# A change to a kernel

A Trainium2 kernel in raw Bass. Each change is traced through the code before it is run; then its result is given, and at the end why.

## The inputs

From the reference program:

~~~python
D_MODEL = 1024
BATCH = 1
SEQ = 256
DEPTH = 2
GRID_W = 64
CTX_LEN = 256
N_MIXERS = 2
EXPAND = 2
D_INNER = EXPAND * D_MODEL
HG_HEAD_DIM = 128
HG_HEADS = D_INNER // HG_HEAD_DIM
HG_CHUNK = 32
N_HG_LAYERS = (DEPTH + 1) // 2
MLA_NOPE_DIM = 128
MLA_ROPE_DIM = 64
MLA_V_DIM = 128
MLA_HEADS = D_INNER // MLA_V_DIM
MLA_Q_RANK = D_MODEL // 4
MLA_KV_RANK = D_MODEL // 8
MLA_SCALE = (MLA_NOPE_DIM + MLA_ROPE_DIM) ** -0.5
N_MLA_LAYERS = DEPTH // 2
ROPE_THETA = 10000.0
ROPE_AXIS_DIM = MLA_ROPE_DIM // 2
Q_BLOCK = 128
NORM_EPS = 1e-6
N_Q_HEADS = 8
N_KV_HEADS = 2
HEAD_DIM = 64
Q_PER_KV = N_Q_HEADS // N_KV_HEADS
ATTN_WIDTH = N_Q_HEADS * HEAD_DIM
KV_WIDTH = N_KV_HEADS * HEAD_DIM
WINDOW = 128
BLOCK = 128
ROPE_BASE = 10000.0
POOL_GROUPS = 4
POOL_GROUP_DIM = 64
POOL_WIDTH = POOL_GROUPS * POOL_GROUP_DIM
POOL_WINDOWS = (2, 4, 8, 16)
FOURIER_GROUPS = 4
FOURIER_GROUP_DIM = 64
FOURIER_WIDTH = FOURIER_GROUPS * FOURIER_GROUP_DIM
N_BRANCHES = 3
D_FF = 2816
def setup_inputs(seed=0):
    out = dict(first_inputs(seed))
    for name, value in second_inputs(seed + 1).items():
        if name != "x":
            out[name + "_2"] = value
    return out
def setup_inputs(seed=0):
    import zlib
    import numpy as np
    out = dict(_drawn_inputs(seed))
    spreads = {}
    factors = {'mla_qa_norm': 2.774,
     'ctx_2': 4.292,
     'norm_mix_2': 8.0,
     'norm_ffn_2': 8.0,
     'attn_sink_2': 8.0,
     'pool_scale_2': 8.0}
    for name, (base, spread) in spreads.items():
        noise = np.random.default_rng([zlib.crc32(name.encode()), seed]).standard_normal(out[name].shape)
        drawn = base * np.exp(spread * noise) if base else spread * noise
        out[name] = __import__('jax').numpy.asarray(drawn.astype(out[name].dtype))
    for name, factor in factors.items():
        out[name] = (out[name] * factor).astype(out[name].dtype)
    return out
~~~

## The kernel

This version passes the check below. Parts that the changes do not touch are left out, as marked.

~~~python
import concourse.bass as bass
from concourse import mybir
from contextlib import ExitStack, contextmanager
import numpy as np
D = 1024
KT = D // 128
CTX = 256
LAT = 256
T = CTX + LAT
NG = T // 128
EPS = 1e-6
HG_HEADS = 16
# ... lines 13 to 17 left out
QB_W = 192
# ... lines 19 to 22 left out
D_FF = 2816
FT = D_FF // 128
# ... lines 25 to 31 left out
def raised(n):
    return n + 1
class Steps:
    def __init__(self, eng, sem):
        self.eng, self.sem, self.n = eng, sem, 0
# ... lines 37 to 41 left out
    def link(self, ins):
        self.mark(ins)
        self.settle()
# ... lines 45 to 78 left out
    def wait_loaded(self, eng, name, j, turn):
        s = self.stages[name]
        eng.wait_ge(self.loaded[j], s["loads"][j] + 16 * s["parts"][j] * (turn + 1))
# ... lines 82 to 94 left out
def build(nc, w, const, out):
    F32, I32 = mybir.dt.float32, mybir.dt.int32
    ALU, ACT, AX = mybir.AluOpType, mybir.ActivationFunctionType, mybir.AxisListType.X
    V, S, PE = nc.vector, nc.scalar, nc.tensor
    ctx = ExitStack()
    with ctx:
        def sb(name, words, dt=F32):
            return ctx.enter_context(nc.sbuf_tensor(name, [128, words], dt))[:, :]
        def sem(name):
            return ctx.enter_context(nc.semaphore(name))
        ps = ctx.enter_context(nc.psum_tensor("ps", [128, 8, 512], F32))[:, :, :]
        STAT = 7
        def view(ap, *dims, at=0):
            return bass.AP(ap.tensor, ap.offset + at, [list(ap.ap[0])] + [list(d) for d in dims])
        xT = sb("xT", KT * T).rearrange("p (k t) -> p k t", k=KT)
        hT = sb("hT", KT * T).rearrange("p (k t) -> p k t", k=KT)
        ring_mem = sb("ring_mem", Ring.WORDS)
        ident = sb("ident", 128)
        ones = sb("ones1024", 128)
        VEC = 520
        vecs = sb("vecs", VEC)
        COND, PRE, POST, MIX, FFN, FINAL, OG, QAG, KVG, PSC, ADAB, MODB, CONV = (
# ... lines 117 to 120 left out
        mod_b = [sb(f"mod_b{i}", 96).rearrange("p (m c) -> p m c", c=2) for i in range(2)]
        coef = sb("coef", 16).rearrange("p (m c) -> p m c", c=2)
        rstd = sb("rstd", T)
        root = sb("root", T)
        sink = sb("sink", 16)
        ARENA = 29100
        arena = sb("arena", ARENA)
# ... lines 128 to 135 left out
        at = Place()
# ... lines 137 to 139 left out
        at = Place()
# ... lines 141 to 157 left out
        at = Place()
# ... lines 159 to 173 left out
        at = Place()
        brT = at(8 * T).rearrange("p (k t) -> p k t", k=8)
        yT = at(8 * T).rearrange("p (k t) -> p k t", k=8)
# ... lines 177 to 199 left out
        brg = at(3 * T).rearrange("p (b t) -> p b t", b=3)
        ctx2_in = view(pooled, (D, 2), (1, D))
        at = Place()
# ... lines 203 to 209 stand in the diff
        dve_step, act_step, pool_step = sem("dve_step"), sem("act_step"), sem("pool_step")
        vec_turned, vec_ready, x_turned, x_copied = sem("vec_turned"), sem("vec_ready"), sem("x_turned"), sem("x_copied")
        rows_kept, mod_turned, coef_ready = sem("rows_kept"), sem("mod_turned"), sem("coef_ready")
        mod_loaded, mod_used = sem("mod_loaded"), sem("mod_used")
        ada1_loaded, ada1_summed = [sem(f"ada1_loaded{j}") for j in range(4)], sem("ada1_summed")
        sig_c, sil_ready = sem("sig_c"), sem("sil_ready")
        mod_ready = sem("mod_ready")
        squared, stat_summed, root_ready, normed, h_ready = (
            sem("squared"), sem("stat_summed"), sem("root_ready"), sem("normed"), sem("h_ready"))
        proj_full, act_freed, dve_freed, sig_ready = sem("proj_full"), sem("act_freed"), sem("dve_freed"), sem("sig_ready")
        kc_ready = sem("kc_ready")
        unpacked, moved, lv_full, lv_free, merged = (
            sem("unpacked"), sem("moved"), sem("lv_full"), sem("lv_free"), sem("merged"))
        kt_full, kt_free, st_full, st_ready, o_full, o_squared, ms_full, rt_ready, o_ready = (
            sem("kt_full"), sem("kt_free"), sem("st_full"), sem("st_ready"), sem("o_full"), sem("o_squared"),
            sem("ms_full"), sem("rt_ready"), sem("o_ready"))
        y_kept, x_added = sem("y_kept"), sem("x_added")
        mp_full, mp_act_kept, mp_dve_kept, rot_full, z_signed, z_kept = (
            sem("mp_full"), sem("mp_act_kept"), sem("mp_dve_kept"), sem("rot_full"), sem("z_signed"), sem("z_kept"))
        s_full, s_max, s_exp, p_ready, pt_full, pt_kept, pv_full, pv_kept = (
            sem("s_full"), sem("s_max"), sem("s_exp"), sem("p_ready"), sem("pt_full"), sem("pt_kept"), sem("pv_full"),
            sem("pv_kept"))
        in_full, in_act_kept, in_dve_kept, qj_ready, k_turned = (
            sem("in_full"), sem("in_act_kept"), sem("in_dve_kept"), sem("qj_ready"), sem("k_turned"))
        br_full, br_act_kept, br_dve_kept = sem("br_full"), sem("br_act_kept"), sem("br_dve_kept")
# ... lines 235 to 241 stand in the diff
        ring.stage("hg_out", 4, 2048, 2, [1] * 4)
        ring.stage("mla_a", 2, 2048, 1, [1, 2])
        ring.stage("mla_z", 4, 2048, 2, [1] * 4)
        ring.stage("mla_b", 2, 1280, PAIRS // 2, [5, 5])
        ring.stage("mla_out", 4, 2048, 2, [1] * 4)
        for l in range(2):
            ring.stage(f"in{l}", 5, 2048, 1, [1, 4, 4, 1, 1])
            ring.stage(f"merge{l}", 4, 2048, 4, [1, 1, 1, 4])
            ring.stage(f"out{l}", 4, 2048, 1, [1] * 4)
# ... lines 251 to 264 stand in the diff
            between()
# ... lines 266 to 288 stand in the diff
                return ("ada_w", 0, 2) if s == 0 else ("ada_w", 1, 0)
            if isinstance(i, int) and i == PAIRS - 1:
                return ("ada_w", 1, 1 + s)
# ... lines 292 to 296 left out
        def mod_keep_scalar(act, number, bank, full, count):
# ... lines 298 to 300 left out
            S.activation(mod_rows, bank[:, 0:256], ACT.Copy).then_inc(rows_kept, 1)
# ... lines 302 to 306 left out
        def mod_add_vector(dve, number, bank, dst, group, bias):
            dve.wait_ge(mod_turned, number + 1)
            V.tensor_tensor(view(dst, (4, 4), (2, 2), (1, 2), at=group * 16), view(bank, (32, 4), (128, 2), (1, 2), at=256),
                            view(vecs, (2, 4), (1, 2), (0, 2), at=group * 8 + bias), ALU.add).then_inc(mod_ready, 1)
        def mod_half_tensor(pe, bank, cond, half, wm):
            for k in range(half * 4, half * 4 + 4):
                for c in range(4):
                    mm = PE.matmul(bank[c * 32:c * 32 + 32, 0:256], sil_cols[:, cond * 16 + 2 * k:cond * 16 + 2 * k + 32],
                                   wm[:, k % 4, c * 256:c * 256 + 256], start=k == 0, stop=k == 7)
            return mm
# ... lines 317 to 330 stand in the diff
        VROWS = (112, 48, 96, 88, 88, 88)
        conv = w["conv_w_2"].rearrange("l c (k p) -> (l c k) p", p=128)
        VSRC = [((0, 0, 8), rows(w["c_ctx"])), ((0, 8, 16), rows2(w["c"])), ((0, 16, 24), rows(w["c_ctx_2"])),
# ... lines 334 to 339 left out
        eps = sb("eps", 1)
# ... lines 341 to 350 left out
        def strip(name, j, k):
            return ring.slot(name, j).rearrange("p (k n) -> p k n", k=k)
        HG_ORDER = (2, 3, 0, 4, 1)
        @block.sync
        def _(sp):
# ... lines 356 to 403 left out
            def mla_b(j, t):
# ... lines 405 to 408 left out
                for k in range(2):
                    src = wk["mla_w_qb"][0][:, k, bass.ds(pair * (2 * QB_W), 2 * QB_W)].rearrange("p (h c) -> p h c", h=2)
# ... lines 411 to 414 left out
            for l in range(2):
# ... lines 416 to 423 left out
                def merge(j, t):
# ... lines 425 to 427 left out
                    cols = bass.ds(t * 256, 256)
                    a = w["w_br_attn_2"][l].rearrange("(h j p) n -> h p j n", h=2, p=64)
                    return [(s[0:64, 0:4, :], a[0][:, :, cols]), (s[64:128, 0:4, :], a[1][:, :, cols]),
                            (s[:, 4:6, :], wk["w_br_pool_2"][l][:, :, cols]), (s[:, 6:8, :], wk["w_br_four_2"][l][:, :, cols])]
                ring.fill(sp, f"merge{l}", merge)
                ring.fill(sp, f"out{l}", lambda j, t: [(strip(f"out{l}", j, 8), wk["w_out_2"][l][:, :, j * 256:j * 256 + 256])])
                ring.fill(sp, f"up{l}", lambda j, t: [
# ... lines 435 to 444 stand in the diff
            mm.then_inc(strips_used, 1)
        def comb(buf, h, u=None):
            n = (PC if u is None else 128) // (2 * h)
            return view(buf, (2 * h, n), (PC + h, 2), (1, h), at=0 if u is None else u * 128)
        def ada_group_tensor(pe, t):
            for j in range(4):
                if t == 0:
                    ring.wait_loaded(pe, "ada0", j, 0)
                    wj = strip("ada0", j, 2)
                else:
                    pe.wait_ge(ada1_loaded[j], 16)
                    wj = ada1_mem[:, 2 * j:2 * j + 2, :]
# ... lines 457 to 521 left out
        LV = (3, 4)
        KTB = (2, 5)
        STB = (3, 4, 2)
# ... lines 525 to 596 left out
        def outer_tensor(pe, name, src, n, kts, freed, freed_base, ready, done=()):
            def turn(t, reused):
                for j in range(4):
                    if reused or j >= len(done):
                        ring.wait_loaded(pe, name, j, t)
                    if reused:
                        pe.wait_ge(freed, (t - 1) * 4 + (freed_base + j + 1))
                    wj = strip(name, j, kts)
                    k0 = 0 if reused or j >= len(done) else done[j]
                    for k in range(k0, kts):
                        if not reused and j == 0:
                            ready(k)
                        mm = PE.matmul(ps[:, j, 0:n], wj[:, k, :], src(k), start=k == 0, stop=k == kts - 1)
                    strip_used(mm)
            turn(0, False)
            with pe.Fori(1, ring.stages[name]["turns"]) as t:
                turn(t, True)
        def wait_strip(eng, name, j, t):
            s = ring.stages[name]
            eng.wait_ge(strips_used, t * s["slots"] + (s["first"] + j + 1))
# ... lines 617 to 728 left out
        def att_scores_tensor(pe, l, u):
            b = base(l)
            j, g = att_units(l)[u]
            bank = att_banks(u)
# ... lines 733 to 752 left out
        def in_tensor(pe, l):
            b = base(l)
            c0 = CTX * l
            n, groups = T - c0, range(2 * l, NG)
# ... lines 757 to 771 stand in the diff
                    ring.wait_loaded(pe, name, 2, 0)
                wj = strip(name, 1 + j // 2, 8)
                for k in range(8):
                    mm = PE.matmul(ps[:, 2 + j, 0:n], wj[:, k, (j % 2) * 128:(j % 2) * 128 + 128], hT[:, k, c0:T],
# ... lines 776 to 778 left out
                else:
                    mm.then_inc(in_full, 1)
            lat = slice(CTX - c0, T - c0)
            for s, first_bank in ((3, 6), (4, 0)):
# ... lines 783 to 793 left out
                wj = strip(name, s, 8)
# ... lines 795 to 807 left out
        def attend_tensor(pe, l, between):
# ... lines 809 to 811 left out
            def values(u):
                j, g = units[u]
                pe.wait_ge(pt_kept, raised(b["unit"] + u + 1))
                pe.wait_ge(k_turned, b["kt"] + u + 1)
                if j >= 2:
                    pe.wait_ge(pv_kept, raised(b["pvk"] + j - 1))
                nk, nq, q0 = (2, 256, 0) if g == 0 else (4, 128, g * 128)
                for kg in range(nk):
                    for h2 in range(2):
                        mm = PE.matmul(ps[head(h2), att_out(j), q0:q0 + nq], vb[:, kg, head(h2)], PTb[:, h2, kg * nq:kg * nq + nq],
                                       start=kg == 0, stop=kg == nk - 1)
                mm.then_inc(pv_full, 1)
# ... lines 824 to 871 left out
        def merge_tensor(pe, l):
            b = base(l)
            n, c0 = T - CTX * l, CTX * l
            name = f"merge{l}"
            pe.wait_ge(pv_kept, raised(b["pvk"] + 4))
            with pe.Fori(0, 4) as t:
                for m in range(2):
                    for j in range(3):
# ... lines 880 to 883 left out
                        wj = strip(name, j, 8)
# ... lines 885 to 893 left out
                    pe.wait_ge(mg_read, raised(t * 2 + (m + 8 * l)))
                    wj = strip(name, 3, 8)
# ... lines 896 to 901 left out
                strip_used(mm)
        def wait_merge(eng, l, t, m, bank):
            if m == 1 and bank in (0, 1, 2, 5):
                wait_strip(eng, f"merge{l}", min(bank, 3), t)
# ... lines 906 to 945 stand in the diff
            pe.wait_ge(x_loaded, 32)
            for k in range(KT):
                if k >= 4:
                    pe.wait_ge(x_copied, k - 3)
                for g in range(NG):
# ... lines 951 to 954 left out
            for n, rows in enumerate(VROWS):
                bank, col = (6, at_) if n < 5 else (4, 0)
# ... lines 957 to 959 left out
            norm_tensor(pe, "hg_pre", lambda k: hT[:, k, :], ones, T)
# ... lines 961 to 993 left out
            outer_tensor(pe, "hg_out", lambda k: oz[:, k, :], T, 16, y_kept, 0, o_heads, (EARLY, EARLY))
            norm_tensor(pe, "hg_post", lambda k: oz[:, k, :], ones, T)
            norm_tensor(pe, "mla_pre", lambda k: hT[:, k, :], ones, T)
            mla_in_tensor(pe)
            mla_pairs_tensor(pe)
            pe.wait_ge(pv_kept, raised(8))
            pe.wait_ge(ctx2_loaded, 16)
            for k in range(KT):
                for g in range(2):
                    mm = PE.transpose(ps[:, 4 + k // 2, (k % 2) * 256 + g * 128:(k % 2) * 256 + g * 128 + 128],
                                      ctx2_in[:, g, k * 128:k * 128 + 128], ident)
                if k % 2:
                    mm.then_inc(x_turned, 1)
            outer_tensor(pe, "mla_out", lambda k: ozm[:, k, :], LAT, 16, y_kept, 8, lambda k: None)
            pe.wait_ge(x_copied, KT + 4)
# ... lines 1009 to 1033 stand in the diff
            m = idx % 2
            first_turn = isinstance(i, int) and i == 0
            if idx < 4:
# ... lines 1037 to 1041 left out
                S.activation(k_st[:, d, m * T:m * T + T], bank, ACT.Sigmoid, scale=-1.0).then_inc(act_freed, 1)
# ... lines 1043 to 1178 left out
        def up_scalar(act, l):
# ... lines 1180 to 1182 left out
            with act.Fori(0, FT // 2) as t:
                for j in range(2):
# ... lines 1185 to 1188 left out
                    for part in range(2):
                        S.activation(acc[:, 2 * j + part, 0:n], ps[:, 2 * j + part, 0:n], ACT.Identity,
                                     scale=tap(1, f, part)).then_inc(tap_ready, 1)
# ... lines 1192 to 1196 left out
        def _(act):
# ... lines 1198 to 1209 left out
            xcol = lambda k: xT[:, k, :]
# ... lines 1211 to 1236 left out
            norm_scalar(act, "hg_post", lambda k: hT[:, k, :], lambda k: oz[:, k, :], T)
            act.wait_ge(x_added, 8)
            norm_scalar(act, "mla_pre", xcol, lambda k: hT[:, k, :], T)
            modulate_scalar(act, "mla_pre", mod_a[1], (0, 1))
            mla_scalar(act)
# ... lines 1242 to 1266 stand in the diff
                dve.wait_ge(o_full, raised(i * 2))
            dve.wait_ge(act_freed, i * 6 + 4)
            dve.wait_ge(dve_freed, i * 4 + 2)
            V.tensor_tensor(view(Qw, (PC, 2), (1, PC)), view(q_st, (0, 2), (1, PC)), f_st, ALU.mult)
# ... lines 1271 to 1274 left out
            V.tensor_tensor(k_sum, k_st[:, 0, :], k_st[:, 1, :], ALU.add).then_inc(unpacked, 1)
        def hg_scores_vector(dve, st, i, term):
            src = [ps[:, LV[b], :].rearrange("p (u t) -> p u t", u=4) for b in range(2)]
# ... lines 1278 to 1297 left out
        def hg_states_vector(dve, st, i):
            for s in range(3):
                dve.wait_ge(st_full, i * 3 + s + 1)
                for hd in range(2):
                    for d in range(2):
                        src = ps[:, STB[s], (hd * 2 + d) * 128:(hd * 2 + d) * 128 + 128]
                        dst = St[:, d, hd, s, :]
                        if s == 0:
                            ins = V.tensor_copy(dst, src)
                        else:
                            tot = Tw[:, d * PC + (hd * 4 + CHAIN[d][s]) * 128:][:, 0:1]
                            ins = V.scalar_tensor_tensor(dst, St[:, d, hd, s - 1, :], tot, src, ALU.mult, ALU.add)
# ... lines 1310 to 1442 left out
        def att_top_vector(dve, st, l, u):
# ... lines 1444 to 1448 left out
            part = lambda k: view(stb, (nh, 2), (1, nh), at=(u % 2) * 20 + k * 4)
# ... lines 1450 to 1453 left out
        def attend_vector(dve, st, l):
            b = base(l)
            units = att_units(l)
            for u, (j, g) in enumerate(units):
# ... lines 1458 to 1461 left out
                for c in range(n):
                    x = view(sc, (1, nk), at=(u % 2) * 2 * T + c * nk)
                    ins = V.tensor_scalar(x, x, stb[:, u % 2, 4, c:c + 1], None, ALU.mult)
# ... lines 1465 to 1486 left out
        def merge_vector(dve, st, l):
            n, c0 = T - CTX * l, CTX * l
            with st.loop(0, 4, 2) as t:
                for m in range(2):
                    M = t * 2 + m
                    dve.wait_ge(y_ready, raised(M + 8 * l))
                    for j in range(3):
                        dve.wait_ge(gates_ready, raised(M * 3 + (24 * l + j + 1)))
                        wait_merge(dve, l, t, m, 3 + j)
                        ins = V.tensor_tensor(brg[:, j, 0:n], ps[:, 3 + j, 0:n], gts[:, j, 0:n], ALU.mult)
                    ins.then_inc(mg_read, 1)
# ... lines 1498 to 1518 stand in the diff
                return vecs[:, bass.ds(f + (CONV + (l * 3 + k) * 44 + part * FT), 1)]
            with st.loop(0, FT // 2, 4) as t:
                for j in range(2):
                    f = t * 2 + j
                    dve.wait_ge(tap_ready, f * 2 + (2 * FT * l + 2))
                    for k, (d0, s0) in ((0, (1, 0)), (2, (0, 1))):
                        for part in range(2):
                            a = 2 * j + part
                            dst = view(acc, (256, ns), (1, 255), at=a * T + d0)
                            src = ps[:, a, 0:n].rearrange("p (s t) -> p s t", s=ns)[:, :, s0:s0 + 255]
                            ins = V.scalar_tensor_tensor(dst, src, tap(k, f, part), dst, ALU.mult, ALU.add)
                        if k == 0:
                            st.link(ins)
                        else:
                            ins.then_inc(conv_ready, 1)
                for j in range(2):
                    f = t * 2 + j
# ... lines 1536 to 1546 stand in the diff
            V.memset(ones, 1.0 / 1024)
            V.memset(eps, EPS)
            for n, raised_sem in enumerate((rt_ready, o_ready, z_kept, pt_kept, pv_kept, gates_ready, mg_read, y_ready, hid_ready, o_full)):
# ... lines 1550 to 1552 left out
            def columns_in(k):
                dve.wait_ge(x_turned, k + 1)
                V.tensor_copy(xT[:, k, :], ps[:, k % 4, :]).then_inc(x_copied, 1)
# ... lines 1556 to 1565 left out
            xcol = lambda k: xT[:, k, :]
# ... lines 1567 to 1606 left out
            dve.wait_ge(h_ready, h_end["hg_pre"])
# ... lines 1608 to 1611 left out
            dve.wait_ge(x_added, 8)
            modulate_coef(st, mod_a[1][:, 8:16, :], vecs[:, PRE + 8:PRE + 16])
            mla_vector(dve, st)
            for n in range(4):
                dve.wait_ge(x_turned, KT + n + 1)
                V.tensor_copy(xT[:, 2 * n:2 * n + 2, 0:CTX], ps[:, 4 + n, :].rearrange("p (k t) -> p k t", k=2)).then_inc(x_copied, 1)
# ... lines 1618 to 1650 stand in the diff
                pool.wait_ge(st_ready, i)
            wait_apart(pool, act_freed, i * 6 + 6)
            nc.gpsimd.tensor_copy(Tw, f_st.rearrange("p d c -> p (d c)"))
            nc.gpsimd.tensor_copy(v_w, v_st).then_inc(moved, 1)
        @block.gpsimd
        def _(pool):
            pool.dma_start(ident, const["ident"]).then_inc(tab_loaded, 16)
# ... lines 1658 to 1661 left out
            pool.wait_ge(o_ready, raised(2 * PAIRS))
# ... lines 1663 to 1672 left out
def tables():
# ... lines 1674 to 1681 left out
    row, col = np.floor(pos / 64).astype(f), (pos % 64).astype(f)
# ... lines 1683 to 1686 left out
    def turn(half):
        r = np.zeros((128, 128), f)
        for p in range(128):
            if (p // half) % 2 == 0:
                r[p + half, p] = -1
            else:
                r[p - half, p] = 1
        return r
# ... lines 1695 to 1735 left out
        return nc.dram_tensor(name, a.shape, mybir.dt.from_np(a.dtype), kind="ExternalInput").ap()
# ... lines 1737 to 1742 left out
~~~

## The check

Each version is built for the chip and then run in the instruction-level simulator with its race detector on. The run must end, and the outputs must be finite and agree with the reference within bounds. A version can fail by a data race, a semaphore race, a deadlock, NaN or inf, wrong values, a read of memory that it has not written, or a refusal by the build. The simulator fills memory that was never written with NaN and refuses most reads of bytes that still belong to an earlier tile.

## Change 1, to the kernel above

~~~diff
--- before.py
+++ after.py
@@ -203,7 +203,7 @@
         hid = at(FT * T).rearrange("p (f t) -> p f t", f=FT)
         acc = at(4 * T).rearrange("p (b t) -> p b t", b=4)
         sgf = at(2 * T).rearrange("p (b t) -> p b t", b=2)
-        o_out = arena[:, 0:2 * D].rearrange("p (g d) -> p g d", g=2)
+        o_out = acc.rearrange("p b t -> p (b t)").rearrange("p (g d) -> p g d", g=2)
         loaded = [sem(f"slot{j}_loaded") for j in range(6)]
         strips_used = sem("strips_used")
         x_loaded, ctx2_loaded, vec_loaded, tab_loaded, msk_loaded = sem("x_loaded"), sem("ctx2_loaded"), sem("vec_loaded"), sem("tab_loaded"), sem("msk_loaded")
@@ -235,7 +235,7 @@
         mg_full, gates_ready, mg_read, y_ready, out_full = (
             sem("mg_full"), sem("gates_ready"), sem("mg_read"), sem("y_ready"), sem("out_full"))
         tap_ready, conv_ready, sf_ready, hid_ready = sem("tap_ready"), sem("conv_ready"), sem("sf_ready"), sem("hid_ready")
-        o_turned, out_kept, out_stored = sem("o_turned"), sem("out_kept"), sem("out_stored")
+        o_turned, out_kept, out_copied, out_stored = sem("o_turned"), sem("out_kept"), sem("out_copied"), sem("out_stored")
         ring = Ring(ring_mem, loaded, strips_used)
         ring.stage("ada0", 4, 2048, 1, [1] * 4)
         ring.stage("hg_in", 5, 2048, PAIRS, [1] * 5)
@@ -251,14 +251,29 @@
             ring.stage(f"up{l}", 2, 2048, FT // 2, [2] * 2)
             ring.stage(f"down{l}", 4, FT * 128, 2, [1] * 4)
         NORMS = [("hg_pre", 8), ("hg_post", 8), ("mla_pre", 8), ("qa", 2), ("kva", 1), ("mla_post", 8),
-                 ("mix0", 8), ("ffn0", 8), ("mix1", 8), ("ffn1", 8), ("final", 8)]
+                 ("mix0", 8), ("ffn0_a", 8), ("ffn0_b", 8), ("mix1_a", 8), ("mix1_b", 8), ("ffn1_a", 8), ("ffn1_b", 8),
+                 ("final_a", 8), ("final_b", 8)]
         norm_no = {name: n for n, (name, _) in enumerate(NORMS)}
         sq_base = {name: sum(k for _, k in NORMS[:n]) for n, (name, _) in enumerate(NORMS)}
-        HNORMS = [("hg_pre", 2), ("mla_pre", 2), ("mix0", 2), ("ffn0", 2), ("mix1", 2), ("ffn1", 1)]
-        h_no = {name: n for n, (name, _) in enumerate(HNORMS)}
+        HNORMS = [("hg_pre", 2), ("mla_pre", 2), ("mix0", 2), ("ffn0_a", 1), ("ffn0_b", 1), ("mix1_a", 1), ("mix1_b", 1),
+                  ("ffn1_a", 1), ("ffn1_b", 1), ("final_a", 1), ("final_b", 1)]
+        coef_no = {name: n for n, name in enumerate(("hg_pre", "mla_pre", "mix0", "ffn0", "mix1", "ffn1"))}
+        XB = dict(hg_out=0, mla_out=8, out0=16, down0=32, out1=44, down1=60)
+        def x_part(l, name, part, k):
+            if name == "out":
+                return XB[f"out{l}"] + (8 if part == "_b" else 0) + k + 1
+            return XB[f"down{l}"] + (4 if part == "_b" and k >= 4 else 0) + k + 1
+        STATS = {"ffn0_a": (4, 0), "ffn0_b": (5, 0), "mix1_a": (4, 0), "mix1_b": (5, 0), "ffn1_a": (4, 0), "ffn1_b": (5, 0),
+                 "final_a": (4, 0), "final_b": (5, 0)}
+        def stat(name, n):
+            bank, col = STATS.get(name, (STAT, 0))
+            return ps[:, bank, col:col + n]
+        def halves(l):
+            n = T - CTX * l
+            return [("_a", 0, n // 2), ("_b", n // 2, n)]
         h_base = {name: 8 * sum(p for _, p in HNORMS[:n]) for n, (name, _) in enumerate(HNORMS)}
         h_end = {name: h_base[name] + 8 * p for name, p in HNORMS}
-        def norm_scalar(act, name, src, sq, n, between=lambda: None):
+        def norm_scalar(act, name, src, sq, n, between=lambda: None, at=0):
             k_n = dict(NORMS)[name]
             for k in range(k_n):
                 S.activation(sq(k), src(k), ACT.Square).then_inc(squared, 1)
@@ -266,23 +281,23 @@
             act.wait_ge(stat_summed, norm_no[name] + 1)
             if norm_no[name]:
                 act.wait_ge(normed, sq_base[name])
-            S.activation(root[:, 0:n], ps[:, STAT, 0:n], ACT.Sqrt, bias=eps, scale=8.0 / k_n).then_inc(root_ready, 1)
+            S.activation(root[:, at:at + n], stat(name, n), ACT.Sqrt, bias=eps, scale=8.0 / k_n).then_inc(root_ready, 1)
         def norm_tensor(pe, name, sq, ones_, n):
             k_n = dict(NORMS)[name]
             if norm_no[name]:
                 pe.wait_ge(root_ready, norm_no[name])
             for k in range(k_n):
                 pe.wait_ge(squared, sq_base[name] + k + 1)
-                mm = PE.matmul(ps[:, STAT, 0:n], ones_, sq(k), start=k == 0, stop=k == k_n - 1)
+                mm = PE.matmul(stat(name, n), ones_, sq(k), start=k == 0, stop=k == k_n - 1)
             mm.then_inc(stat_summed, 1)
-        def norm_vector(dve, st, name, n):
+        def norm_vector(dve, st, name, n, at=0):
             dve.wait_ge(root_ready, norm_no[name] + 1)
-            st.link(V.reciprocal(rstd[:, 0:n], root[:, 0:n]))
+            st.link(V.reciprocal(rstd[:, at:at + n], root[:, at:at + n]))
         def modulate_coef(st, scale, gain):
             V.scalar_tensor_tensor(coef, scale, 1.0, view(gain, (1, 8), (0, 2)), ALU.add, ALU.mult).then_inc(coef_ready, 1)
-        def normed_vector(name, src, c0, c1):
+        def normed_vector(name, src, c0, c1, at=0):
             for k in range(8):
-                V.tensor_tensor(hT[:, k, c0:c1], src(k), rstd[:, 0:c1 - c0], ALU.mult).then_inc(normed, 1)
+                V.tensor_tensor(hT[:, k, c0:c1], src(k), rstd[:, at:at + c1 - c0], ALU.mult).then_inc(normed, 1)
         MOD_COLS = 1024
         def mod_tiles(i, s):
             if isinstance(i, int) and i == 0:
@@ -317,14 +332,19 @@
         def mod_target(name, l):
             return (mod_a if name == "ada_w" else mod_b)[l], (ADAB + 24 * l if name == "ada_w" else MODB + 48 * l)
         def modulate_scalar(act, name, shift, halves):
-            act.wait_ge(coef_ready, h_no[name] + 1)
+            act.wait_ge(coef_ready, coef_no[name] + 1)
             for k in range(8):
                 act.wait_ge(normed, sq_base[name] + k + 1)
                 for c in halves:
                     cols = slice(c * 256, c * 256 + 256)
                     S.activation(hT[:, k, cols], hT[:, k, cols], ACT.Identity, scale=coef[:, k, c:c + 1],
                                  bias=shift[:, k, c:c + 1]).then_inc(h_ready, 1)
-        FINAL_READY = h_base["ffn1"] + 8 + 8
+        def modulate_part_scalar(act, name, part, shift, cols, c):
+            act.wait_ge(coef_ready, coef_no[name] + 1)
+            for k in range(8):
+                act.wait_ge(normed, sq_base[name + part] + k + 1)
+                S.activation(hT[:, k, cols], hT[:, k, cols], ACT.Identity, scale=coef[:, k, c:c + 1],
+                             bias=shift[:, k, c:c + 1]).then_inc(h_ready, 1)
         TAB_ALL = 16 * (1 + 10 + 8)
         rows = lambda ap: ap.rearrange("(k p) -> k p", p=128)
         rows2 = lambda ap: ap.rearrange("l (k p) -> (l k) p", p=128)
@@ -435,10 +455,11 @@
                     (strip(f"up{l}", j, 8)[:, :, 0:128], wk["w_up_2"][l][:, :, bass.ds((t * 2 + j) * 128, 128)]),
                     (strip(f"up{l}", j, 8)[:, :, 128:256], wk["w_up_2"][l][:, :, bass.ds((t * 2 + j) * 128 + D_FF, 128)])])
                 ring.fill(sp, f"down{l}", lambda j, t: [(strip(f"down{l}", j, FT), wk["w_down_2"][l][:, :, bass.ds(t * 512 + j * 128, 128)])])
-            for g in range(4):
+            for g in range(2):
                 sp.wait_ge(out_kept, g + 1)
-            sp.dma_start(out[0].rearrange("(g p) d -> p g d", p=128), o_out).then_inc(out_stored, 16)
-            sp.wait_ge(out_stored, 16)
+                sp.wait_ge(out_copied, g + 1)
+                sp.dma_start(out[0][g * 128:g * 128 + 128, :], o_out[:, g, :]).then_inc(out_stored, 16)
+            sp.wait_ge(out_stored, 32)
         def wait_h(pe, name, k):
             pe.wait_ge(h_ready, h_base[name] + dict(HNORMS)[name] * (k + 1))
         def strip_used(mm):
@@ -757,15 +778,26 @@
             name = f"in{l}"
             ring.wait_loaded(pe, name, 0, 0)
             wj = strip(name, 0, 8)
-            for k in range(8):
-                wait_h(pe, f"mix{l}", k)
-                mm = PE.matmul(ps[:, 0, :], wj[:, k, 0:128], hT[:, k, :], start=k == 0, stop=k == 7)
-            mm.then_inc(in_full, 1)
-            for g in range(NG):
+            def keys(norm, lo, hi):
                 for k in range(8):
-                    mm = PE.matmul(ps[:, 1, g * 128:g * 128 + 128], hT[:, k, g * 128:g * 128 + 128], wj[:, k, 128:256],
-                                   start=k == 0, stop=k == 7)
-            strip_used(mm)
+                    wait_h(pe, norm, k)
+                    mm = PE.matmul(ps[:, 0, lo:hi], wj[:, k, 0:128], hT[:, k, lo:hi], start=k == 0, stop=k == 7)
+                if hi == T:
+                    mm.then_inc(in_full, 1)
+            def values(g0, g1):
+                for g in range(g0, g1):
+                    for k in range(8):
+                        mm = PE.matmul(ps[:, 1, g * 128:g * 128 + 128], hT[:, k, g * 128:g * 128 + 128], wj[:, k, 128:256],
+                                       start=k == 0, stop=k == 7)
+                return mm
+            if l == 0:
+                keys("mix0", 0, T)
+            else:
+                keys("mix1_a", 0, CTX)
+                norm_tensor(pe, "mix1_b", lambda k: hT[:, k, CTX:T], ones, LAT)
+                values(0, 2)
+                keys("mix1_b", CTX, T)
+            strip_used(values(2 * l, NG))
             ring.wait_loaded(pe, name, 1, 0)
             for j in range(4):
                 if j == 2:
@@ -906,40 +938,96 @@
             else:
                 eng.wait_ge(mg_full, t * 8 + (32 * l + (4 if m else 1) + bank))
         def out_tensor(pe, l):
-            n, c0 = T - CTX * l, CTX * l
+            c0 = CTX * l
+            name = f"out{l}"
             pe.wait_ge(gates_ready, raised(24 * l + 24))
-            for j in range(4):
-                ring.wait_loaded(pe, f"out{l}", j, 0)
-                wj = strip(f"out{l}", j, 8)
-                for m in range(2):
-                    for k in range(8):
-                        if j == 0 and m == 0:
-                            pe.wait_ge(y_ready, raised(8 * l + k + 1))
-                        mm = PE.matmul(ps[:, 2 * j + m, 0:n], wj[:, k, m * 128:m * 128 + 128], yT[:, k, c0:T],
-                                       start=k == 0, stop=k == 7)
-                    if m == 0:
-                        mm.then_inc(out_full, 1)
-                strip_used(mm)
+            for part, lo, hi in halves(l):
+                for j in range(4):
+                    ring.wait_loaded(pe, name, j, 0)
+                    wj = strip(name, j, 8)
+                    for m in range(2):
+                        for k in range(8):
+                            if part == "_a" and j == 0 and m == 0:
+                                pe.wait_ge(y_ready, raised(8 * l + k + 1))
+                            mm = PE.matmul(ps[:, 2 * j + m, lo:hi], wj[:, k, m * 128:m * 128 + 128], yT[:, k, c0 + lo:c0 + hi],
+                                           start=k == 0, stop=k == 7)
+                        if part == "_a" or m == 0:
+                            mm.then_inc(out_full, 1)
+                    if part == "_b":
+                        strip_used(mm)
+                        if j == 0:
+                            pe.wait_ge(x_added, x_part(l, "out", "_a", 4))
+                            ffn_norm_tensor(pe, l, "_a")
+        def ffn_norm_tensor(pe, l, part):
+            _, lo, hi = halves(l)["_a_b".index(part) // 2]
+            norm_tensor(pe, f"ffn{l}{part}", lambda k: hT[:, k, lo:hi], ones, hi - lo)
         def up_tensor(pe, l):
             n, c0 = T - CTX * l, CTX * l
             name = f"up{l}"
-            def turn(t, reused):
+            def first():
+                for part, lo, hi in halves(l):
+                    for j in range(2):
+                        ring.wait_loaded(pe, name, j, 0)
+                        wj = strip(name, j, 8)
+                        for m in range(2):
+                            for k in range(8):
+                                if j == 0 and m == 0:
+                                    wait_h(pe, f"ffn{l}{part}", k)
+                                mm = PE.matmul(ps[:, 2 * j + m, lo:hi], wj[:, k, m * 128:m * 128 + 128], hT[:, k, c0 + lo:c0 + hi],
+                                               start=k == 0, stop=k == 7)
+                            if part == "_a" and j == 0 and m == 0:
+                                ffn_norm_tensor(pe, l, "_b")
+                        if part == "_b":
+                            strip_used(mm)
+            def turn(t):
                 for j in range(2):
                     ring.wait_loaded(pe, name, j, t)
-                    if reused:
-                        pe.wait_ge(conv_ready, t * 2 + (j - 1 + FT * l))
+                    pe.wait_ge(conv_ready, t * 2 + (j - 1 + FT * l))
                     wj = strip(name, j, 8)
                     for m in range(2):
                         for k in range(8):
-                            if not reused and j == 0 and m == 0:
-                                wait_h(pe, f"ffn{l}", k)
                             mm = PE.matmul(ps[:, 2 * j + m, 0:n], wj[:, k, m * 128:m * 128 + 128], hT[:, k, c0:T],
                                            start=k == 0, stop=k == 7)
                     strip_used(mm)
-            turn(0, False)
+            first()
             with pe.Fori(1, FT // 2) as t:
-                turn(t, True)
-        XB = dict(hg_out=0, mla_out=8, out0=16, down0=24, out1=32, down1=40)
+                turn(t)
+        def down_tensor(pe, l):
+            n = T - CTX * l
+            name = f"down{l}"
+            for j in range(4):
+                ring.wait_loaded(pe, name, j, 0)
+                wj = strip(name, j, FT)
+                for k in range(FT):
+                    if j == 0:
+                        pe.wait_ge(hid_ready, raised(FT * l + k + 1))
+                    mm = PE.matmul(ps[:, 4 + j, 0:n], wj[:, k, :], hid[:, k, 0:n], start=k == 0, stop=k == FT - 1)
+                strip_used(mm)
+            pe.wait_ge(conv_ready, FT * (l + 1))
+            for part, lo, hi in halves(l):
+                for j in range(4):
+                    ring.wait_loaded(pe, name, j, 1)
+                    wj = strip(name, j, FT)
+                    for k in range(FT):
+                        mm = PE.matmul(ps[:, j, lo:hi], wj[:, k, :], hid[:, k, lo:hi], start=k == 0, stop=k == FT - 1)
+                    if part == "_a":
+                        mm.then_inc(out_full, 1)
+                        continue
+                    strip_used(mm)
+                    if j == 0:
+                        if l == 0:
+                            norm_tensor(pe, "mix1_a", lambda k: hT[:, k, 0:CTX], ones, CTX)
+                        else:
+                            norm_tensor(pe, "final_a", lambda k: hT[:, k, 0:128], ones, 128)
+                    if j == 2 and l == 1:
+                        final_tensor(pe, "_a")
+        def final_tensor(pe, part):
+            g = "_a_b".index(part) // 2
+            for k in range(KT):
+                wait_h(pe, "final" + part, k)
+                mm = PE.transpose(ps[:, (6, 0)[g] + k // 4, k % 4 * 128:k % 4 * 128 + 128], hT[:, k, g * 128:g * 128 + 128], ident)
+                if k % 4 == 3:
+                    mm.then_inc(o_turned, 1)
         @block.tensor
         def _(pe):
             pe.wait_ge(tab_loaded, 16)
@@ -1009,25 +1097,17 @@
             norm_tensor(pe, "mla_post", lambda k: ozm[:, k, :], ones, LAT)
             for l in range(2):
                 n, c0 = T - CTX * l, CTX * l
-                norm_tensor(pe, f"mix{l}", lambda k: hT[:, k, :], ones, T)
+                if l == 0:
+                    norm_tensor(pe, "mix0", lambda k: hT[:, k, :], ones, T)
                 in_tensor(pe, l)
                 attend_tensor(pe, l, lambda: spectra_tensor(pe, l))
                 branches_tensor(pe, l)
                 merge_tensor(pe, l)
                 out_tensor(pe, l)
-                norm_tensor(pe, f"ffn{l}", lambda k: hT[:, k, 0:n], ones, n)
                 up_tensor(pe, l)
-                pe.wait_ge(conv_ready, FT * (l + 1))
-                outer_tensor(pe, f"down{l}", lambda k: hid[:, k, 0:n], n, FT, x_added, XB[f"down{l}"],
-                             lambda k: pe.wait_ge(hid_ready, raised(FT * l + k + 1)))
-            norm_tensor(pe, "final", lambda k: hT[:, k, 0:LAT], ones, LAT)
-            pe.wait_ge(h_ready, FINAL_READY)
-            for k in range(KT):
-                for g in range(2):
-                    mm = PE.transpose(ps[:, k // 2, (k % 2) * 256 + g * 128:(k % 2) * 256 + g * 128 + 128],
-                                      hT[:, k, g * 128:g * 128 + 128], ident)
-                if k % 2:
-                    mm.then_inc(o_turned, 1)
+                down_tensor(pe, l)
+            norm_tensor(pe, "final_b", lambda k: hT[:, k, 128:256], ones, 128)
+            final_tensor(pe, "_b")
         def hg_project_scalar(act, i, idx):
             wait_projected(act, i, idx)
             bank = ps[:, idx % 2, :]
@@ -1242,25 +1322,39 @@
             y_scalar(act, "mla_out", LAT, 8)
             act.wait_ge(y_kept, 16)
             norm_scalar(act, "mla_post", lambda k: hT[:, k, 0:LAT], lambda k: ozm[:, k, :], LAT)
+            def x_ready(l, name, part, cols):
+                def src(k):
+                    act.wait_ge(x_added, x_part(l, name, part, k))
+                    return xT[:, k, cols]
+                return src
             for l in range(2):
-                n, c0 = T - CTX * l, CTX * l
-                act.wait_ge(x_added, 16 + 16 * l)
-                act.wait_ge(x_copied, KT + 4)
-                norm_scalar(act, f"mix{l}", xcol, lambda k: hT[:, k, :], T)
-                modulate_scalar(act, f"mix{l}", mod_b[l][:, 0:8, :], (0, 1))
+                c0 = CTX * l
+                if l == 0:
+                    act.wait_ge(x_added, 16)
+                    act.wait_ge(x_copied, KT + 4)
+                    norm_scalar(act, "mix0", xcol, lambda k: hT[:, k, :], T)
+                    modulate_scalar(act, "mix0", mod_b[0][:, 0:8, :], (0, 1))
+                else:
+                    for c, part in enumerate(("_a", "_b")):
+                        cols = slice(c * 256, c * 256 + 256)
+                        norm_scalar(act, "mix1" + part, x_ready(0, "down", part, cols), lambda k: hT[:, k, cols], 256, at=c * 256)
+                        modulate_part_scalar(act, "mix1", part, mod_b[1][:, 0:8, :], cols, c)
                 in_scalar(act, l)
                 attend_scalar(act, l)
                 branches_scalar(act, l)
                 merge_scalar(act, l)
-                act.wait_ge(x_added, 24 + 16 * l)
-                norm_scalar(act, f"ffn{l}", lambda k: xT[:, k, c0:T], lambda k: hT[:, k, 0:n], n)
-                modulate_scalar(act, f"ffn{l}", mod_b[l][:, 24:32, :], range(l, 2))
+                for c, (part, lo, hi) in enumerate(halves(l)):
+                    cols = slice(c0 + lo, c0 + hi)
+                    norm_scalar(act, f"ffn{l}{part}", x_ready(l, "out", part, cols), lambda k: hT[:, k, lo:hi], hi - lo, at=lo)
+                    modulate_part_scalar(act, f"ffn{l}", part, mod_b[l][:, 24:32, :], cols, c if l == 0 else 1)
                 up_scalar(act, l)
-            act.wait_ge(x_added, 48)
-            norm_scalar(act, "final", lambda k: xT[:, k, CTX:T], lambda k: hT[:, k, 0:LAT], LAT)
-            for k in range(8):
-                act.wait_ge(normed, sq_base["final"] + k + 1)
-                S.activation(hT[:, k, 0:LAT], hT[:, k, 0:LAT], ACT.Identity, scale=vecs[:, FINAL + k:FINAL + k + 1]).then_inc(h_ready, 1)
+            for g, (part, lo, hi) in enumerate(halves(1)):
+                norm_scalar(act, "final" + part, x_ready(1, "down", part, slice(CTX + lo, CTX + hi)), lambda k: hT[:, k, lo:hi], 128, at=lo)
+                for k in range(8):
+                    act.wait_ge(normed, sq_base["final" + part] + k + 1)
+                    S.activation(hT[:, k, lo:hi], hT[:, k, lo:hi], ACT.Identity, scale=vecs[:, FINAL + k:FINAL + k + 1]).then_inc(h_ready, 1)
+                act.wait_ge(o_turned, 2 * g + 2)
+                S.activation(o_out[:, g, 512:1024], ps[:, (6, 0)[g] + 1, :], ACT.Copy).then_inc(out_copied, 1)
         def hg_unpack_vector(dve, st, i):
             first = isinstance(i, int) and i == 0
             if not first:
@@ -1498,21 +1592,21 @@
                     dve.wait_ge(mg_read, raised(M + (8 * l + 1)))
                     st.link(V.tensor_tensor(brg[:, 0, 0:n], brg[:, 0, 0:n], brg[:, 1, 0:n], ALU.add))
                     V.tensor_tensor(view(yT, (1, n), at=M * T + c0), brg[:, 0, 0:n], brg[:, 2, 0:n], ALU.add).then_inc(y_ready, 1)
-        def add_gated(k, bank, gate, l):
-            for c in range(l, 2):
-                cols = view(xT, (1, 256), at=k * T + c * 256)
-                ins = V.scalar_tensor_tensor(cols, ps[:, bank, (c - l) * 256:(c - l) * 256 + 256],
-                                             gate(k, c), cols, ALU.mult, ALU.add)
-            ins.then_inc(x_added, 1)
-        def out_vector(dve, l):
-            for j in range(4):
-                for m in range(2):
-                    k = 2 * j + m
-                    if m == 0:
-                        dve.wait_ge(out_full, 4 * l + j + 1)
-                    else:
-                        wait_strip(dve, f"out{l}", j, 0)
-                    add_gated(k, k, lambda k, c: mod_b[l][:, 16 + k, c:c + 1], l)
+        def add_gated(k, src, col, gate):
+            x = view(xT, (1, src.shape[-1]), at=k * T + col)
+            return V.scalar_tensor_tensor(x, src, gate, x, ALU.mult, ALU.add)
+        def out_vector(dve, l, part):
+            c0 = CTX * l
+            h, lo, hi = [(h, lo, hi) for h, (p, lo, hi) in enumerate(halves(l)) if p == part][0]
+            for k in range(8):
+                if part == "_a":
+                    dve.wait_ge(out_full, 16 * l + k + 1)
+                elif k % 2 == 0:
+                    dve.wait_ge(out_full, 16 * l + 8 + k // 2 + 1)
+                else:
+                    wait_strip(dve, f"out{l}", k // 2, 0)
+                c = h if l == 0 else 1
+                add_gated(k, ps[:, k, lo:hi], c0 + lo, mod_b[l][:, 16 + k, c:c + 1]).then_inc(x_added, 1)
         def up_vector(dve, st, l):
             n, ns = T - CTX * l, 2 - l
             def tap(k, f, part):
@@ -1536,11 +1630,22 @@
                     dve.wait_ge(sf_ready, f + (FT * l + 1))
                     st.link(V.tensor_tensor(acc[:, 2 * j, 0:n], acc[:, 2 * j, 0:n], acc[:, 2 * j + 1, 0:n], ALU.mult))
                     V.tensor_tensor(view(hid, (1, n), at=f * T), acc[:, 2 * j, 0:n], sgf[:, j, 0:n], ALU.mult).then_inc(hid_ready, 1)
-        def down_vector(dve, l):
-            with dve.Fori(0, 2) as t:
-                for j in range(4):
-                    wait_strip(dve, f"down{l}", j, t)
-                    add_gated(t * 4 + j, j, lambda k, c: view(mod_b[l], (1, 1), at=(k + 40) * 2 + c), l)
+        def down_first_vector(dve, l):
+            for j in range(4):
+                wait_strip(dve, f"down{l}", j, 0)
+                for c in range(l, 2):
+                    ins = add_gated(j, ps[:, 4 + j, (c - l) * 256:(c - l) * 256 + 256], c * 256, mod_b[l][:, 40 + j, c:c + 1])
+                ins.then_inc(x_added, 1)
+        def down_vector(dve, l, part):
+            c0 = CTX * l
+            h, lo, hi = [(h, lo, hi) for h, (p, lo, hi) in enumerate(halves(l)) if p == part][0]
+            for j in range(4):
+                if part == "_a":
+                    dve.wait_ge(out_full, 16 * l + 12 + j + 1)
+                else:
+                    wait_strip(dve, f"down{l}", j, 1)
+                c = h if l == 0 else 1
+                add_gated(4 + j, ps[:, j, lo:hi], c0 + lo, mod_b[l][:, 44 + j, c:c + 1]).then_inc(x_added, 1)
         @block.vector
         def _(dve):
             st = Steps(dve, dve_step)
@@ -1618,33 +1723,37 @@
             dve.wait_ge(h_ready, h_end["mla_pre"])
             post_vector(dve, st, "mla_post", mod_a[1][:, 16:24, :], vecs[:, POST + 8:POST + 16], CTX, LAT)
             for l in range(2):
-                n, c0 = T - CTX * l, CTX * l
-                def mix_coef():
-                    dve.wait_ge(x_added, 16 + 16 * l)
-                    modulate_coef(st, mod_b[l][:, 8:16, :], vecs[:, MIX + 8 * l:MIX + 8 * l + 8])
-                if l == 1:
-                    mix_coef()
-                norm_vector(dve, st, f"mix{l}", T)
-                normed_vector(f"mix{l}", xcol, 0, T)
+                c0 = CTX * l
                 if l == 0:
-                    mix_coef()
+                    norm_vector(dve, st, "mix0", T)
+                    normed_vector("mix0", xcol, 0, T)
+                    dve.wait_ge(x_added, 16)
+                    modulate_coef(st, mod_b[0][:, 8:16, :], vecs[:, MIX:MIX + 8])
                 in_vector(dve, st, l)
                 attend_vector(dve, st, l)
                 branches_vector(dve, l)
                 merge_vector(dve, st, l)
-                out_vector(dve, l)
-                dve.wait_ge(h_ready, h_end[f"mix{l}"])
+                dve.wait_ge(h_ready, h_end["mix0" if l == 0 else "mix1_b"])
                 modulate_coef(st, mod_b[l][:, 32:40, :], vecs[:, FFN + 8 * l:FFN + 8 * l + 8])
-                norm_vector(dve, st, f"ffn{l}", n)
-                normed_vector(f"ffn{l}", lambda k: xT[:, k, c0:T], c0, T)
+                for part, lo, hi in halves(l):
+                    out_vector(dve, l, part)
+                    norm_vector(dve, st, f"ffn{l}{part}", hi - lo, at=lo)
+                    normed_vector(f"ffn{l}{part}", lambda k: xT[:, k, c0 + lo:c0 + hi], c0 + lo, c0 + hi, at=lo)
                 up_vector(dve, st, l)
-                down_vector(dve, l)
-            norm_vector(dve, st, "final", LAT)
-            normed_vector("final", lambda k: xT[:, k, CTX:T], 0, LAT)
-            for n in range(4):
-                dve.wait_ge(o_turned, n + 1)
-                V.tensor_copy(o_out[:, :, n * 256:n * 256 + 256].rearrange("p g (k f) -> p k g f", k=2),
-                              ps[:, n, :].rearrange("p (k g f) -> p k g f", k=2, g=2)).then_inc(out_kept, 1)
+                down_first_vector(dve, l)
+                if l == 0:
+                    dve.wait_ge(h_ready, h_end["ffn0_b"])
+                    modulate_coef(st, mod_b[1][:, 8:16, :], vecs[:, MIX + 8:MIX + 16])
+                for c, (part, lo, hi) in enumerate(halves(l)):
+                    down_vector(dve, l, part)
+                    if l == 0:
+                        norm_vector(dve, st, "mix1" + part, 256, at=lo)
+                        normed_vector("mix1" + part, lambda k: xT[:, k, lo:hi], lo, hi, at=lo)
+                    else:
+                        norm_vector(dve, st, "final" + part, 128, at=lo)
+                        normed_vector("final" + part, lambda k: xT[:, k, CTX + lo:CTX + hi], lo, hi, at=lo)
+                        dve.wait_ge(o_turned, 2 * c + 1)
+                        V.tensor_copy(o_out[:, c, 0:512], ps[:, (6, 0)[c], :]).then_inc(out_kept, 1)
         def move_pool(pool, i):
             if not (isinstance(i, int) and i == 0):
                 pool.wait_ge(o_full, raised(i * 2))
~~~

### Trace

1. The hunks in order.
- `o_out` moves from `arena[:, 0:2*D]` onto `acc`.
- Semaphore `out_copied` is added.
- `NORMS` and `HNORMS` split ffn0, mix1, ffn1 and final into `_a`/`_b`. `coef_no`, `XB`, `x_part`, `STATS` (banks 4, 5) and `halves` appear.
- The norm helpers gain `at`, and `modulate_part_scalar` is new.
- SP stores two row groups, each after `out_kept` and `out_copied`.
- `in_tensor` splits keys (bank 0) and values (bank 1) for l=1.
- `out_tensor`, the first turn of `up_tensor`, and `down_tensor` run in halves. Down turn 0 uses banks 4-7, turn 1 uses banks 0-3.
- `final_tensor` writes banks 6, 7 and then 0, 1.
- The ACT and DVE bodies follow, with per-k waits on `x_added`.

2. Counts of `out_full`. Out part a raises it 8 times, part b 4 times (m==0), down part a 4 times: 16 per layer. DVE waits for `16*l+k+1` (1..8), `16*l+8+k//2+1` (9..12) and `16*l+12+j+1` (13..16). For l=1 these are 17..24, 25..28 and 29..32. They match.

3. Counts of `x_added`. 16 come before the loop. Out0 adds 16 (to 32), down0 adds 4+4+4 (44), out1 adds 16 (60), down1 adds 12 (72). `XB` holds 16, 32, 44, 60. `x_part` for down0: part a, k=7 gives 40; part b, k=3 gives 36, whose full-width write is already done; part b, k=4 gives 41 and k=7 gives 44. Correct.

4. Counts of `h_ready`. Two passes of 8 for mix0, then 8 for each split part; `wait_h` multiplies k+1 by 1 there. The final parts raise 8 each. `coef_ready` goes hg_pre, mla_pre, mix0, ffn0, mix1, ffn1 in DVE order, as `coef_no` says. Is `coef` overwritten early? The mix1 coefficients wait for `h_end["ffn0_b"]`, the ffn ones for `h_end` of the mix. Closed.

5. Strips. In out, both halves read four resident strips, and `strip_used` comes only in part b, in order 0..3. Up releases slots 0 and 1 in part b. Down turn 0 releases four and turn 1 releases four in part b; the `wait_strip(dve, "down", j, 1)` number matches. No refill is needed between halves, so the ring cannot block.

6. Cycle in out? After b's j=0, PE waits for `x_part(l,"out","_a",4)`, which is XB+5, and then for eight squares. Those need DVE part a, fed by the eight `out_full` already raised. DVE then waits for root from ACT, which waits for `stat_summed`. No edge returns to b's j=1.

7. Cycle in down and final? For l=1 DVE does a, norm, normed, then waits for `o_turned` 1 before reading part b. PE reaches `final_tensor("_a")` after b's j=2, having waited on nothing of DVE's part b. ACT waits for `o_turned` 2, copies, and goes to `final_b`. PE then does j=3 and `final_b`. This drains.

8. Up, first turn. PE does part a j=0 m=0, then `ffn_norm_tensor(pe, l, "_b")`, which needs squares of part b. ACT does those after modulating a, DVE after adding b. PE needs h_ready of a only. The b half comes next, and both strips release after it, so the ACT and DVE tap waits cover full banks. Turn t=1 waits for `conv_ready` 1 at j=0 (l=0) and 2 at j=1, as before.

9. hT bytes. For l=1, squares of ffn1_a land in columns 0:128 and normed values in 256:384; part b uses 128:256 and 384:512. The first square waits for an out-projection add, and PE's earlier reads of hT precede that projection in program order. For l=0, squares and normed values share columns, with root_ready between. Mix1 squares wait for `x_added` from down0, after all up matmuls. Final squares use 0:128 and 128:256, no longer read.

10. Does DVE read its own xT add stale? `normed_vector` follows `root_ready`, which follows ACT squares waiting on every `x_added` of that part. The order goes through semaphores, so the same-engine hazard is met. `rstd` and `root` use disjoint `at` ranges, and `norm_vector` links the reciprocal.

11. PSUM bytes of the statistics. Bank 4 columns 0:256 (l=0) held part a's k=4 product; `x_added` at XB+5 says DVE has read it. Part b's k=4 goes to columns 256:512. Bank 5 is written after squares of part b, hence after all part a reads. Its start flag clears written bits over the bank; the Trainium skill's PSUM page says data stay, and no group is open there.

12. Bank sharing with disjoint columns. Does PE write bank 0 columns 256:512 in out part b with DVE's read of columns 0:256 ordered before it? No printed wait orders them. The same holds for down part b, for ACT's Sqrt on bank 4 against b's k=4, for keys of mix1_a in bank 0 against DVE's part b read, for the up first half, and for the bank 5 statistic of ffn_b. The bytes never overlap. The PSUM page asks for guarding by bank × quadrant, as simultaneous access is an error.

13. Can they meet in time? DVE reads bank 0's part a right after `out_full` 1, while PE still has seven banks of eight matmuls each. Sqrt on bank 4 starts while PE fills banks 2 and 3. Part b's banks 0 and 5 are read before PE finishes strip 3. In down each bank is 22 matmuls, longer still. Actual overlap looks unlikely, though not excluded by a wait.

14. Down banks. Turn 0 writes 4-7 after `hid_ready`; stat bank 5 and banks 6, 7 of out were consumed before h_ready of ffn_b. Turn 1 waits for `conv_ready` FT*(l+1). Stat bank 4 for mix1_a follows squares, hence the read of down_first. Bank 5 likewise.

15. Output. `acc` is 4*512 = 2048 words, exactly 2*1024, contiguous. Its last readers end before `hid_ready`, which down needs. DVE writes words 0:512 of group c from bank 6 or 0, ACT words 512:1024 from bank 7 or 1, after `o_turned` 2c+1 and 2g+2. k//4 and k%4*128 place features right. Rows of `out[0]` are g*128 onwards; the final wait is 32. ACT and DVE may read PSUM into SBUF, so the operands are legal.

16. Names such as `h_base["mix1"]` in left-out lines cannot be seen; no guess is made.

17. Weighing: counts, bytes and progress all close. The riskiest access is the half-bank writing of step 12: bytes are disjoint and timing keeps them apart, but a bank-level ordering check would report a race. For the one reused byte range in out, `pe.wait_ge(x_added, x_part(l, "out", "_a", 4))` closes it. The forecast is a pass, with a bank race as the main alternative.

Verdict before the run: it passes the check (chance of passing: 66 in 100).

### Result

The version failed with a data race.

~~~text
PsumBankConflict: PSUM bank conflict (core 0): PE WRITE(ps) and the earlier DVE READ(ps) both use PSUM bank 0, partitions 0-31, and nothing orders them: the earlier instruction is DVE instruction #988 and engine PE is only synchronized with DVE instructions through #986.
Prior Instruction I-8156 : DVE TensorScalarPtr wait:S[out_full]>=1 out=[dt.float32@xT_set:[[4096, 128], [1, 256]]] in=[dt.float32@ps_set:[[4096, 128], [1, 256]], dt.float32@mod_b0_set+32:[[96, 128], [1, 1]], dt.float32@xT_set:[[4096, 128], [1, 256]]] op0=AluOpType.mult reverse0=False op1=AluOpType.add reverse1=False apply_transpose=False is_tensor_scalar_addr=False is_scalar_tensor_tensor=True is_tensor_tensor_scan=False negate_second_output=False  update:S[x_added]++1
Current Instruction I-3529 :  PE Matmult wait:S[slot0_loaded]>=672 out=[dt.float32@ps_set+256:[[4096, 128], [1, 256]]] in=[dt.float32@arena_set+4352:[[29100, 128], [1, 256]], dt.float32@ring_mem_set:[[12288, 128], [1, 128]]] start_tensor_calc=True stop_tensor_calc=False tile_size=(128, 128) tile_position=(0, 0) 
~~~

## Trying a fix

Step 12 of the trace found this: PE's part b matmul (`slot0_loaded>=672`, `ps_set+256`) meets DVE #988's part a read (`out_full>=1`) in bank 0, PE being synchronized only through #986. The shared banks in out, up, down and mix1 need consumer waits on PE.

~~~diff
--- before.py
+++ after.py
@@ -794,4 +794,5 @@
                 keys("mix0", 0, T)
             else:
+                pe.wait_ge(x_added, x_part(0, "down", "_b", 4))
                 keys("mix1_a", 0, CTX)
                 norm_tensor(pe, "mix1_b", lambda k: hT[:, k, CTX:T], ones, LAT)
@@ -947,4 +948,8 @@
                     wj = strip(name, j, 8)
                     for m in range(2):
+                        if part == "_b":
+                            pe.wait_ge(x_added, x_part(l, "out", "_a", 2 * j + m))
+                            if 2 * j + m == 4:
+                                pe.wait_ge(root_ready, norm_no[f"ffn{l}_a"] + 1)
                         for k in range(8):
                             if part == "_a" and j == 0 and m == 0:
@@ -977,4 +982,5 @@
                                                start=k == 0, stop=k == 7)
                             if part == "_a" and j == 0 and m == 0:
+                                pe.wait_ge(x_added, x_part(l, "out", "_b", 5))
                                 ffn_norm_tensor(pe, l, "_b")
                         if part == "_b":
@@ -990,4 +996,5 @@
                                            start=k == 0, stop=k == 7)
                     strip_used(mm)
+            pe.wait_ge(x_added, x_part(l, "out", "_b", 0))
             first()
             with pe.Fori(1, FT // 2) as t:
@@ -1007,4 +1014,6 @@
             for part, lo, hi in halves(l):
                 for j in range(4):
+                    if part == "_b":
+                        pe.wait_ge(x_added, x_part(l, "down", "_a", 4 + j))
                     ring.wait_loaded(pe, name, j, 1)
                     wj = strip(name, j, FT)
~~~

Each half-bank write now follows the DVE add or ACT `Sqrt` that last read its bank, including bank 4 before part b and bank 5 before the ffn_b statistic. Every awaited add is fed by matmuls already issued, so no cycle should form. The new risk is a miscounted wait, or a bank or byte conflict in left-out lines that the first message hid. The listed counts agree, which makes a pass likely. Chance of passing: 82 in 100.

The patched version passed the check.

The run confirms that the waits together close the reported pair and let the kernel finish with correct values; the patched version was not run on a chip. The patch cures the fault and keeps every half split. It gives up the overlap of PE's next write to a bank with DVE's or ACT's read there. No run tested the up, down, `mix1_a`, bank 4 or bank 5 waits alone.

## Why change 1 failed

The rule that decides the case: a PSUM write and a read by another engine in the same bank × quadrant need an order, whatever columns they touch. The Trainium skill's PSUM page states it.

Before the change the out and down projections wrote each output bank at full width before DVE read it, and `outer_tensor` waited on `freed` before reuse.

On a chip, simultaneous access raises `PSUM_COLLISION` even at disjoint columns. PE has seven other part-a banks to fill before this write, so whether the pair overlaps in time is unsettled (not run).

The trace in hindsight. Step 12 found the exact pair: "No printed wait orders them." Step 13 then discarded it with "Actual overlap looks unlikely", and step 17 forecast a pass, although the check runs a race detector and its printed list of failures begins with a data race. Timing is not an order. Putting the skill page's bank × quadrant rule beside the missing wait settled it before the run.

The `x_added` wait that step 17 quotes does close the reused bytes of bank 4, but it sits after the bank 0 and bank 1 writes of part b and so cannot order those.

Step 11 closed bank 5 against part a's reads only. The first matmul of `ffn0_b` needs one square, hence `x_added` for k=0, while DVE may still read part b's k=5 in bank 5. Step 12 lists that pair, and by the code nothing orders it, nor its down, `mix1_a` keys and up pairs. The patched version puts a wait before each of them.

To carry over. When a full-bank output is split into column halves so that one engine reads a half while TensorE writes the other, look for a semaphore wait ordering each read and write by bank × quadrant; disjoint columns and favourable timing do not replace it.
